# Later, split scheduling of the mixer constants: one merged mask load, then the constant arithmetic, both moved from early in the first FFN to a later point in the weight stream

A Trainium2 kernel in Tile, reviewed for correctness before it was run.

## The reference

~~~python
import jax, jax.numpy as jnp
from jax import lax
import numpy as np
D_MODEL = 2048
BATCH = 1
SEQ = 256
DEPTH = 1
EPS = 1e-6
A_HEADS = 16
A_KV_HEADS = 4
A_HEAD_DIM = 64
A_WIDTH = A_HEADS * A_HEAD_DIM
A_KV_WIDTH = A_KV_HEADS * A_HEAD_DIM
WINDOW = 128
BLOCK = 128
ROT_DIM = A_HEAD_DIM // 4
ROPE_THETA = 500000.0
B_HEADS = 8
B_KEY_DIM = 128
B_VAL_DIM = 128
B_KEY_WIDTH = B_HEADS * B_KEY_DIM
B_WIDTH = B_HEADS * B_VAL_DIM
CHUNK = 64
FF_DIM = 5632
PLE_DIM = 256
SPLITS = (A_WIDTH, A_KV_WIDTH, A_KV_WIDTH, B_KEY_WIDTH, B_KEY_WIDTH, B_WIDTH, B_WIDTH, D_MODEL, D_MODEL)
IN_DIM = A_WIDTH + 2 * A_KV_WIDTH + 2 * B_KEY_WIDTH + 2 * B_WIDTH + 2 * D_MODEL
kernel_name = "hybrid_swa_sink_hgrn2_macaron_ple"
def rmsnorm(x, w):
    x32 = x.astype(jnp.float32)
    y = x32 * lax.rsqrt(jnp.mean(x32 * x32, axis=-1, keepdims=True) + EPS)
    return (y * w.astype(jnp.float32)).astype(x.dtype)
def swiglu(h, w_gate, w_up, w_down):
    return (jax.nn.silu(h @ w_gate) * (h @ w_up)) @ w_down
def partial_rope(t, positions):
    t32 = t.astype(jnp.float32)
    rot, rest = t32[..., :ROT_DIM], t32[..., ROT_DIM:]
    inv_freq = jnp.power(jnp.float32(ROPE_THETA), -jnp.arange(0, ROT_DIM, 2, dtype=jnp.float32) / ROT_DIM)
    ang = positions.astype(jnp.float32)[..., None] * inv_freq
    cos, sin = jnp.cos(ang)[:, :, None, :], jnp.sin(ang)[:, :, None, :]
    x1, x2 = rot[..., :ROT_DIM // 2], rot[..., ROT_DIM // 2:]
    out = jnp.concatenate([x1 * cos - x2 * sin, x2 * cos + x1 * sin, rest], axis=-1)
    return out.astype(t.dtype)
def sliding_window_attention(q, k, v, sinks):
    b, s = q.shape[0], q.shape[1]
    nb = s // BLOCK
    g = A_HEADS // A_KV_HEADS
    qb = q.reshape(b, nb, BLOCK, A_KV_HEADS, g, A_HEAD_DIM)
    kb = k.reshape(b, nb, BLOCK, A_KV_HEADS, A_HEAD_DIM)
    vb = v.reshape(b, nb, BLOCK, A_KV_HEADS, A_HEAD_DIM)
    def with_prev(t):
        prev = jnp.pad(t[:, :-1], ((0, 0), (1, 0), (0, 0), (0, 0), (0, 0)))
        return jnp.concatenate([prev, t], axis=2)
    kk, vv = with_prev(kb), with_prev(vb)
    scale = A_HEAD_DIM ** -0.5
    scores = jnp.einsum('bnqhgd,bnkhd->bnhgqk', qb, kk).astype(jnp.float32) * scale
    qi = jnp.arange(BLOCK)[:, None]
    kj = jnp.arange(2 * BLOCK)[None, :]
    dist = qi + BLOCK - kj
    blk = jnp.arange(nb)[:, None, None]
    allowed = (dist >= 0) & (dist < WINDOW) & ((blk > 0) | (kj >= BLOCK))
    scores = jnp.where(allowed[None, :, None, None], scores, -jnp.inf)
    sink = sinks.astype(jnp.float32).reshape(A_KV_HEADS, g)[None, None, :, :, None, None]
    m = jnp.maximum(jnp.max(scores, axis=-1, keepdims=True), sink)
    e = jnp.exp(scores - m)
    denom = jnp.sum(e, axis=-1, keepdims=True) + jnp.exp(sink - m)
    probs = (e / denom).astype(v.dtype)
    o = jnp.einsum('bnhgqk,bnkhd->bnqhgd', probs, vv)
    return o.reshape(b, s, A_WIDTH)
def hgrn2_chunk_step(state, inp):
    q, k, v, log_f = inp
    cum = jnp.cumsum(log_f, axis=2)
    causal = jnp.tril(jnp.ones((CHUNK, CHUNK), dtype=bool))
    diff = cum[:, :, :, None, :] - cum[:, :, None, :, :]
    decay = jnp.exp(jnp.where(causal[None, None, :, :, None], diff, -jnp.inf))
    scores = jnp.einsum('bhtd,bhsd,bhtsd->bhts', q, k, decay)
    o = scores @ v + jnp.einsum('bhtd,bhde->bhte', q * jnp.exp(cum), state)
    last = cum[:, :, -1:, :]
    new_state = jnp.exp(last[:, :, 0, :])[..., None] * state + jnp.einsum('bhsd,bhse->bhde', k * jnp.exp(last - cum), v)
    return new_state, o
def hgrn2(q_pre, f_pre, i_in, lb):
    b, s = q_pre.shape[0], q_pre.shape[1]
    nc = s // CHUNK
    f32 = f_pre.astype(jnp.float32)
    q = jax.nn.silu(q_pre.astype(jnp.float32))
    log_f = jnp.logaddexp(jnp.log(lb), jnp.log1p(-lb) + jax.nn.log_sigmoid(f32))
    k = (1.0 - lb) * jax.nn.sigmoid(-f32)
    v = i_in.astype(jnp.float32)
    def to_chunks(t):
        return t.reshape(b, nc, CHUNK, B_HEADS, t.shape[-1]).transpose(1, 0, 3, 2, 4)
    state0 = jnp.zeros((b, B_HEADS, B_KEY_DIM, B_VAL_DIM), jnp.float32)
    _, o = lax.scan(hgrn2_chunk_step, state0, (to_chunks(q), to_chunks(k), to_chunks(v), to_chunks(log_f)))
    return o.transpose(1, 0, 3, 2, 4).reshape(b, s, B_HEADS, B_VAL_DIM)
def setup_inputs(seed: int = 0) -> dict:
    key = jax.random.key(seed)
    ks = jax.random.split(key, 24)
    def nrm(k, shape, fan_in):
        return jax.random.normal(k, shape, jnp.float32) * fan_in ** -0.5
    def gain(k, shape):
        return 1.0 + 0.02 * jax.random.normal(k, shape, jnp.float32)
    return {
        "x": jax.random.normal(ks[0], (BATCH, SEQ, D_MODEL), jnp.float32),
        "p": jax.random.normal(ks[1], (DEPTH, BATCH, SEQ, PLE_DIM), jnp.float32),
        "positions": jnp.broadcast_to(jnp.arange(SEQ, dtype=jnp.int32), (BATCH, SEQ)),
        "ffn1_norm": gain(ks[2], (DEPTH, D_MODEL)),
        "ffn1_w_gate": nrm(ks[3], (DEPTH, D_MODEL, FF_DIM), D_MODEL),
        "ffn1_w_up": nrm(ks[4], (DEPTH, D_MODEL, FF_DIM), D_MODEL),
        "ffn1_w_down": nrm(ks[5], (DEPTH, FF_DIM, D_MODEL), FF_DIM),
        "mix_norm": gain(ks[6], (DEPTH, D_MODEL)),
        "w_in": nrm(ks[7], (DEPTH, D_MODEL, IN_DIM), D_MODEL),
        "attn_sinks": 0.5 * jax.random.normal(ks[8], (DEPTH, A_HEADS), jnp.float32),
        "hgrn_lower_bound": 0.1 * jax.random.normal(ks[9], (DEPTH + 1, B_KEY_WIDTH), jnp.float32),
        "hgrn_norm": gain(ks[10], (DEPTH, B_WIDTH)),
        "w_up_a": nrm(ks[11], (DEPTH, A_WIDTH, D_MODEL), A_WIDTH),
        "w_up_b": nrm(ks[12], (DEPTH, B_WIDTH, D_MODEL), B_WIDTH),
        "w_out": nrm(ks[13], (DEPTH, D_MODEL, D_MODEL), D_MODEL),
        "ffn2_norm": gain(ks[14], (DEPTH, D_MODEL)),
        "ffn2_w_gate": nrm(ks[15], (DEPTH, D_MODEL, FF_DIM), D_MODEL),
        "ffn2_w_up": nrm(ks[16], (DEPTH, D_MODEL, FF_DIM), D_MODEL),
        "ffn2_w_down": nrm(ks[17], (DEPTH, FF_DIM, D_MODEL), FF_DIM),
        "ple_norm": gain(ks[18], (DEPTH, D_MODEL)),
        "ple_w_gate": nrm(ks[19], (DEPTH, D_MODEL, D_MODEL), D_MODEL),
        "ple_w_proj": nrm(ks[20], (DEPTH, PLE_DIM, D_MODEL), PLE_DIM),
        "final_norm": gain(ks[21], (D_MODEL,)),
    }
def reference(x, p, positions, ffn1_norm, ffn1_w_gate, ffn1_w_up, ffn1_w_down, mix_norm, w_in,
              attn_sinks, hgrn_lower_bound, hgrn_norm, w_up_a, w_up_b, w_out, ffn2_norm,
              ffn2_w_gate, ffn2_w_up, ffn2_w_down, ple_norm, ple_w_gate, ple_w_proj, final_norm):
    b, s = x.shape[0], x.shape[1]
    offsets = np.cumsum(SPLITS)[:-1].tolist()
    lb_all = jnp.cumsum(jax.nn.softmax(hgrn_lower_bound.astype(jnp.float32), axis=0), axis=0)
    for l in range(DEPTH):
        h = rmsnorm(x, ffn1_norm[l])
        x = x + 0.5 * swiglu(h, ffn1_w_gate[l], ffn1_w_up[l], ffn1_w_down[l])
        h = rmsnorm(x, mix_norm[l])
        proj = h @ w_in[l]
        q_a, k_a, v_a, q_b, f_b, i_b, og_b, gate_a, gate_b = jnp.split(proj, offsets, axis=-1)
        q_a = partial_rope(q_a.reshape(b, s, A_HEADS, A_HEAD_DIM), positions)
        k_a = partial_rope(k_a.reshape(b, s, A_KV_HEADS, A_HEAD_DIM), positions)
        v_a = v_a.reshape(b, s, A_KV_HEADS, A_HEAD_DIM)
        out_a = sliding_window_attention(q_a, k_a, v_a, attn_sinks[l])
        lb = lb_all[l].reshape(B_HEADS, B_KEY_DIM)
        o_b = hgrn2(q_b.reshape(b, s, B_HEADS, B_KEY_DIM), f_b.reshape(b, s, B_HEADS, B_KEY_DIM),
                    i_b.reshape(b, s, B_HEADS, B_VAL_DIM), lb)
        o_b = rmsnorm(o_b, hgrn_norm[l].reshape(B_HEADS, B_VAL_DIM)).astype(x.dtype)
        out_b = (o_b * jax.nn.silu(og_b.reshape(b, s, B_HEADS, B_VAL_DIM))).reshape(b, s, B_WIDTH)
        merged = jax.nn.sigmoid(gate_a) * (out_a @ w_up_a[l]) + jax.nn.sigmoid(gate_b) * (out_b @ w_up_b[l])
        x = x + merged @ w_out[l]
        h = rmsnorm(x, ffn2_norm[l])
        x = x + 0.5 * swiglu(h, ffn2_w_gate[l], ffn2_w_up[l], ffn2_w_down[l])
        g = jax.nn.sigmoid(rmsnorm(x, ple_norm[l]) @ ple_w_gate[l])
        x = x + g * (p[l].astype(x.dtype) @ ple_w_proj[l])
    return rmsnorm(x, final_norm)
_drawn_inputs = setup_inputs
def setup_inputs(seed=0):
    import zlib
    import numpy as np
    out = dict(_drawn_inputs(seed))
    spreads = {}
    factors = {'ffn1_norm': 6.663,
     'mix_norm': 6.206,
     'attn_sinks': 200.0,
     'hgrn_lower_bound': 8.0,
     'hgrn_norm': 24.31,
     'ffn2_norm': 25.191,
     'ple_norm': 200.0,
     'final_norm': 21.088,
     'p': 3.05,
     'ple_w_gate': 13.026,
     'ple_w_proj': 3.04}
    for name, (base, spread) in spreads.items():
        noise = np.random.default_rng([zlib.crc32(name.encode()), seed]).standard_normal(out[name].shape)
        drawn = base * np.exp(spread * noise) if base else spread * noise
        out[name] = __import__('jax').numpy.asarray(drawn.astype(out[name].dtype))
    for name, factor in factors.items():
        out[name] = (out[name] * factor).astype(out[name].dtype)
    return out
~~~

## The kernel before

This version passed the check below.

Parts that the change does not touch are left out, as marked.

~~~python
import math
from contextlib import ExitStack
import numpy as np
import concourse.bass as bass
import concourse.tile as tile
from concourse import mybir
from concourse._compat import with_exitstack
F32 = mybir.dt.float32
F32R = mybir.dt.float32r
I32 = mybir.dt.int32
U8 = mybir.dt.uint8
AF = mybir.ActivationFunctionType
ALU = mybir.AluOpType
AX = mybir.AxisListType
P = 128
D = 2048
S = 256
KC = D // P
FF = 5632
EPS = 1e-6
LEVELS = (1, 2, 4, 8, 16, 32, 64)
AHEAD = 4
LEAD = 3
ACTS = 23
PRIO = 3000
class Weights:
    def __init__(self, tc, pool, order, aps):
# ... lines 28 to 35 left out
        self.queues = [[], []]
    def later(self, n, fn):
        self.delayed.append([n, fn])
    def pump(self):
        for d in self.delayed:
# ... lines 41 to 54 left out
    def tile(self, tag, i, bufs, dt=F32R):
        return self.pool.tile([P, 1024], dt, tag=tag, name=f"{tag}{i}", bufs=bufs)
    def load(self, parts=1):
# ... lines 58 to 71 left out
        with self.tc.high_priority(offset=PRIO if i > 12 else 0):
            raw = self.raws[i] = self.tile("raw", i, 8, F32)
# ... lines 74 to 77 left out
    def prep(self, parts=1):
# ... lines 79 to 85 left out
        with self.tc.high_priority(offset=PRIO if i > 12 else 0):
# ... lines 87 to 96 left out
            hi, lo = self.tile("whi", i, 5), self.tile("wlo", i, 5)
# ... lines 98 to 116 left out
FF_SLICES = (((0, 3), (0, 2)), ((3, 5), (2, 4)), ((5, 7), (4, 6)), ((7, 9), (6, 8)), ((9, 11), (8, 11)))
PATTERN = {1: "PSPS", 2: "SPSP"}
MIX = (
# ... lines 120 to 122 left out
GATES = ((0, 1), (), (2,), (3,))
def weight_order():
    order = []
    def add(name, *idx):
        order.append((name, tuple(idx)))
    def block(name, nb, kg1=8, kg0=0):
        for kg in range(kg0, kg1):
# ... lines 130 to 168 left out
def decoder_layer(ctx: ExitStack, tc: tile.TileContext, io, out):
    nc = tc.nc
    const = ctx.enter_context(tc.tile_pool(name="const", bufs=1))
    sb = ctx.enter_context(tc.tile_pool(name="sb", bufs=1))
    psum = ctx.enter_context(tc.tile_pool(name="psum", bufs=1, space=bass.MemoryType.PSUM))
    def acc(name):
        return psum.tile([P, 512], F32, tag="acc", name=name, bufs=4)
    def misc(shape, name):
        return psum.tile(shape, F32, tag="misc", name=name, bufs=4)
# ... lines 178 to 181 left out
    def atile(shape=(P, 2, 2, S), dt=F32R, name="act"):
        return sb.tile(list(shape), dt, tag="act", name=uid(name), bufs=ACTS)
    def etile(shape=(P, 512), name="e"):
        return sb.tile(list(shape), F32, tag="e", name=uid(name), bufs=4)
    def gtile(shape=(P, 2, S), name="g"):
        return sb.tile(list(shape), F32, tag="g", name=uid(name), bufs=3)
    ident = const.tile([P, P], F32, name="ident")
    vecs = const.tile([P, 72], F32, name="vecs")
    ones = const.tile([P, P], F32, name="ones")
    nhalf = const.tile([P, 4], F32, name="nhalf")
    nc.gpsimd.memset(nhalf, -0.5)
    nc.gpsimd.memset(ones, 1.0)
    warm = const.tile([P, 4], F32, name="warm")
    nc.scalar.activation(warm, nhalf, AF.Silu)
    nc.scalar.dma_start(vecs, io["vecs"])
    gains = {n: vecs[:, i * KC:(i + 1) * KC] for i, n in enumerate(("ffn1", "mix", "ffn2", "ple"))}
    hgain = vecs[:, 64:72]
    x = [[sb.tile([P, 512], F32, tag=f"x{t}{nb}", name=f"x{t}{nb}") for nb in range(4)] for t in range(2)]
    W = Weights(tc, sb, weight_order(), io)
    def new_hT(stage):
        return [atile(name=f"hT{stage}") for _ in range(8)]
    def split_scaled(dst, src, g, vector=False):
        if vector:
# ... lines 205 to 211 left out
    def inv_rms(ss, stage):
        r = const.tile([P, ss.shape[1]], F32, name=f"rstd{stage}")
# ... lines 214 to 217 left out
    def broadcast_cols(r, stage):
# ... lines 219 to 223 left out
        rB = sb.tile([P, S], F32, tag="rB", name=f"rB{stage}", bufs=1)
# ... lines 225 to 284 left out
    def scaled_parts(A, q, s, gain, kind):
# ... lines 286 to 288 left out
        if kind == "P":
            A[q] = [atile(name="ap") for _ in range(2)]
            for kp in range(2):
                pt = transposed(xs, kp, "tx")
                for c in range(2):
                    f = 4 * q + 2 * kp + c
                    split_scaled(A[q][kp][:, c], pt[:, c], gain[:, f:f + 1])
            return
        full = [atile([P, 4, 2, P], F32, name="af") for _ in range(2)]
        quarter = full[0].rearrange("p (k c) t n -> p k c t n", k=2)
        for kp in range(2):
            pt = transposed(xs, kp, "tx")
            for c in range(2):
                f = 4 * q + 2 * kp + c
                nc.scalar.activation(quarter[:, kp, c], pt[:, c].rearrange("p (t n) -> p t n", t=2), AF.Copy, scale=gain[:, f:f + 1])
        a11, a21, a12, a22 = (quarter[:, k, :, t] for k in range(2) for t in range(2))
        a5, a6, a7, a3 = (full[1][:, i] for i in range(4))
        for o, u, v in ((a5, a21, a22), (a6, a11, a5), (a7, a21, a11), (a3, a12, a6)):
            nc.vector.tensor_tensor(o, u, v, op=ALU.subtract)
        parts = []
        for i in range(2):
            hi, lo = (atile([P, 4, 2, P], name="as") for _ in range(2))
            nc.scalar.copy(hi, full[i])
            nc.vector.tensor_tensor(lo, full[i], hi.bitcast(F32), op=ALU.subtract)
            parts.append((hi, lo))
        (rh, rl), (ch, cl) = parts
        raw = lambda k, t: lambda c: (rh[:, 2 * k + c, t], rl[:, 2 * k + c, t])
        mix = lambda i: lambda c: (ch[:, i, c], cl[:, i, c])
        A[q] = (raw(0, 0), raw(1, 0), mix(3), mix(1), mix(2), mix(0), raw(1, 1))
    def strassen_group(first, second, A, pattern, silu):
        banks = {}
        done = {}
        P1, P2, Q3, Q6, Q7, Q5, P4, PE_ = range(8)
        def bank(i):
            if i not in banks:
                banks[i] = (acc if i < 4 else misc)(*((uid("ps"),) if i < 4 else ([P, 512], uid("ps"))))
            return banks[i]
        for i in range(7):
            bank(i)
        def todo(i):
            return 6 * pattern.count("S") * (i < 7) + 12 * pattern.count("P") * (i in (P2, Q3, P4, PE_))
        def mm(i, stat, mov):
            done[i] = done.get(i, 0) + 1
            nc.tensor.matmul(bank(i), stat, mov, start=done[i] == 1, stop=done[i] == todo(i))
        def tt(out, b, other, op=ALU.add):
            nc.vector.tensor_tensor(out, banks[b], other, op=op)
        def evict():
            while steps and all(done.get(b) == todo(b) for b in steps[0][0]):
                with tc.high_priority(offset=PRIO + 1000):
                    steps.pop(0)[1]()
        g, u, tmp = (atile([P, 2, 512], F32, name="ff") for _ in range(3))
        p1, v2 = tmp[:, 0], tmp[:, 1]
        steps = {
            "p1": ((P1,), lambda: nc.scalar.copy(p1, banks[P1])),
            "g0": ((P1, P2), lambda: (tt(g[:, 0], P2, p1), silu(g, 0))),
            "v2": ((P1, Q6), lambda: tt(v2, Q6, p1, ALU.subtract)),
            "v3": ((Q6, Q7), lambda: tt(g[:, 1], Q7, v2)),
            "w": ((Q6, Q5), lambda: tt(u[:, 0], Q5, v2)),
            "v4": ((Q7, Q5), lambda: tt(u[:, 1], Q5, g[:, 1])),
            "g1": ((P4, Q5), lambda: (tt(g[:, 1], P4, g[:, 1], ALU.subtract), silu(g, 1))),
            "u0": ((Q3, Q5), lambda: tt(u[:, 0], Q3, u[:, 0])),
            "u1": ((PE_, Q5), lambda: tt(u[:, 1], PE_, u[:, 1])),
        }
        by_end = "p1 g0 v2 v3 w v4 u0 u1 g1" if pattern[-1] == "S" else "p1 v2 v3 w v4 g0 g1 u0 u1"
        steps = [steps[k] for k in by_end.split()]
        for q, kind in enumerate(pattern):
            if kind == "S":
                for role in range(7):
                    hi, lo = (v.rearrange("p (c n) -> p c n", c=2) for v in W.next(("S", first, second, q, role)))
                    for c in range(2):
                        sh, sl = A[q][role](c)
                        mm(role, sh, hi[:, c])
                        mm(role, sl, hi[:, c])
                    for c in range(2):
                        mm(role, A[q][role](c)[0], lo[:, c])
                    evict()
            else:
                for k in range(2):
                    for (name, nb), (b0, b1) in ((first, (P2, P4)), (second, (Q3, PE_))):
                        hi, lo = (v.rearrange("p (c n) -> p c n", c=2) for v in W.next((name, (2 * q + k, nb))))
                        for c in range(2):
                            for t, b in enumerate((b0, b1)):
                                tok = slice(t * P, (t + 1) * P)
                                mm(b, A[q][k][:, c, 0, tok], hi[:, c])
                                mm(b, A[q][k][:, c, 1, tok], hi[:, c])
                        for c in range(2):
                            for t, b in enumerate((b0, b1)):
                                mm(b, A[q][k][:, c, 0, t * P:(t + 1) * P], lo[:, c])
                        evict()
        assert not steps
        return g, u
    def ffn(n, A, hT, r_of, on_block):
        stat = lambda k: hT[k // 2][:, k % 2]
        acts, es = {}, {}
        def to_act(c, kp):
            acts[2 * c + kp] = at = atile()
            transpose_split(at, [es[c][:, t] for t in range(2)], kp)
        for (a, b), (da, db) in FF_SLICES:
            for c in range(a, b):
                gate, up = f"ffn{n}_gate", f"ffn{n}_up"
                if n == 1 and c == 0:
                    pg = block_a(gate, c, stat)
                    e = es[c] = atile([P, 2, 512], F32, name="ff")
                    for t in range(2):
                        nc.scalar.copy(e[:, t], pg[t])
                    pu = block_a(up, c, stat)
                    r = r_of()
                    for t in range(2):
                        nc.scalar.activation(e[:, t], e[:, t], AF.Silu, scale=r[:, t:t + 1])
                        nc.vector.scalar_tensor_tensor(e[:, t], pu[t], r[:, t:t + 1], e[:, t], op0=ALU.mult, op1=ALU.mult)
                    continue
                def silu(g, t):
                    nc.scalar.activation(g[:, t], g[:, t], AF.Silu, scale=1.0 if n == 1 else r_of()[:, t:t + 1])
                e, u = strassen_group((gate, c), (up, c), A, PATTERN[n], silu)
                with tc.high_priority(offset=PRIO + 1000):
                    for t in range(2):
                        if n == 1:
                            nc.vector.tensor_tensor(e[:, t], u[:, t], e[:, t], op=ALU.mult)
                        else:
                            nc.vector.scalar_tensor_tensor(e[:, t], u[:, t], r_of()[:, t:t + 1], e[:, t], op0=ALU.mult, op1=ALU.mult)
                es[c] = e
            late = []
            for c in range(da, b):
                for kp in range(2):
                    if 2 * c + kp in acts:
                        continue
                    late.append(lambda c=c, kp=kp: to_act(c, kp))
            for i, fn in enumerate(late):
                if i < 2:
                    fn()
                else:
                    W.later(i - 1, fn)
            for nb in range(4):
                ps = block_a(f"ffn{n}_down", nb, lambda k: acts[k // 2 + 2 * da][:, k % 2], 2 * (db - da), 2 * da)
                for t in range(2):
                    nc.vector.scalar_tensor_tensor(x[t][nb], ps[t], 0.5, x[t][nb], op0=ALU.mult, op1=ALU.add)
                if db == 11:
                    on_block(nb)
    def next_stage(stage, gain):
        ss = const.tile([P, 2, 4], F32, name=f"ss{stage}")
        hT = new_hT(stage)
        r = []
        def chunks(nb, kp):
            pt = misc([P, 2, S], uid("tx"))
            for c in range(2):
                for t in range(2):
                    i = 2 * kp + c
                    nc.tensor.transpose(pt[:, c, t * P:(t + 1) * P], x[t][nb][:, i * P:(i + 1) * P], ident)
            for c in range(2):
                f = 4 * nb + 2 * kp + c
                split_scaled(hT[2 * nb + kp][:, c], pt[:, c], gain[:, f:f + 1])
        def on_block(nb):
            for kp in range(2):
                W.later(2 + kp, lambda kp=kp: chunks(nb, kp))
            for t in range(2):
                square_sum(ss[:, t, nb:nb + 1], x[t][nb])
            if nb == 3:
                r.append(inv_rms(ss, stage))
        return hT, on_block, r
    hT = new_hT("f1")
    ss = const.tile([P, 2, 4], F32, name="ssf1")
    def load_xt(i):
        xt = gtile(name="xt")
        nc.sync.dma_start(xt, io["xT"][:, 2 * i:2 * i + 2, :])
        for c in range(2):
            k = 2 * i + c
            split_scaled(hT[k // 2][:, k % 2], xt[:, c], gains["ffn1"][:, k:k + 1], vector=(c == 1 and i < 3))
    def load_in_order(dst, src):
        tc.keep_in_program_order(nc.sync.dma_start(dst, src))
    load_xt(0)
    W.prep(parts=2)
    load_xt(1)
    for i in range(2, 5):
        W.prep()
        load_xt(i)
    for i in range(5, 8):
        W.later(i - 4, lambda i=i: load_xt(i))
    def load_x(t, nb):
        load_in_order(x[t][nb], io["x"][t, nb])
        square_sum(ss[:, t, nb:nb + 1], x[t][nb])
    load_in_order(ident, io["ident"])
    for nb in range(4):
        for t in range(2):
            W.later(2 + nb, lambda t=t, nb=nb: load_x(t, nb))
    first = []
    def r_first():
        if not first:
            first.append(inv_rms(ss, "f1"))
        return first[0]
    lmask = const.tile([P, 8, 64], U8, name="lmask")
    pmask = const.tile([P, P], U8, name="pmask")
    cpT = const.tile([P, 2, P], F32, name="cpT")
    sink = const.tile([P, 16], F32, name="sink")
    neg = const.tile([P, 1], F32, name="neg")
    hlb = const.tile([P, 8, 2], F32, name="hlb")
    pos = const.tile([P, 2], I32, name="pos")
    freq = const.tile([P, 8], F32, name="freq")
    lb = const.tile([P, 8], F32, name="lb")
    omlb = const.tile([P, 8], F32, name="omlb")
    cs = const.tile([P, 2, 2, 16], F32, name="cs")
    def mix_constants():
        for t_, n_ in ((cpT, "cpT"), (sink, "sink"), (hlb, "hlb"), (pos, "pos"), (freq, "freq")):
            load_in_order(t_, io[n_])
        nc.gpsimd.memset(neg, -3.0e38)
        wide = atile([P, 512], I32, name="wide")
        load_in_order(wide, io["masks"][:, 0:512])
        nc.vector.tensor_copy(lmask.rearrange("p a s -> p (a s)"), wide)
        wide = atile([P, P], I32, name="wide")
        load_in_order(wide, io["masks"][:, 512:640])
        nc.vector.tensor_copy(pmask, wide)
        lmx = const.tile([P, 8], F32, name="lmx")
        nc.vector.tensor_tensor(lmx, hlb[:, :, 0], hlb[:, :, 1], op=ALU.max)
        nc.vector.tensor_tensor(hlb, hlb, lmx.unsqueeze(2).to_broadcast([P, 8, 2]), op=ALU.subtract)
        nc.scalar.activation(hlb, hlb, AF.Exp)
        nc.vector.tensor_tensor(lmx, hlb[:, :, 0], hlb[:, :, 1], op=ALU.add)
        nc.vector.reciprocal(lmx, lmx)
        nc.vector.tensor_tensor(lb, hlb[:, :, 0], lmx, op=ALU.mult)
        nc.vector.tensor_scalar(omlb, lb, -1.0, 1.0, op0=ALU.mult, op1=ALU.add)
        ang = const.tile([P, 2, 8], F32, name="ang")
        rnd = const.tile([P, 2, 8], F32, name="rnd")
        big = const.tile([P, 2, 8], F32, name="big")
        part = const.tile([P, 2, 8], F32, name="part")
        posf = const.tile([P, 2], F32, name="posf")
        nc.vector.tensor_copy(posf, pos)
        for t in range(2):
            nc.vector.tensor_scalar(ang[:, t], freq, posf[:, t:t + 1], None, op0=ALU.mult)
        two_pi = 2.0 * math.pi
        pieces = []
        rest = two_pi
        for _ in range(5):
            m, e = math.frexp(rest)
            p_ = math.ldexp(math.floor(m * 128) / 128, e)
            pieces.append(p_)
            rest -= p_
        pieces.append(float(np.float32(rest)))
        magic = 12582912.0
        def turns(dst, src, mul):
            nc.vector.tensor_scalar(dst, src, 1.0 / (two_pi * mul), magic, op0=ALU.mult, op1=ALU.add)
            nc.vector.tensor_scalar(dst, dst, -magic, None, op0=ALU.add)
        def less(a, src, n, mul, i):
            nc.vector.scalar_tensor_tensor(a, n, -pieces[i] * mul, src, op0=ALU.mult, op1=ALU.add)
        turns(big, ang, 4096.0)
        for i in range(4):
            less(part, part if i else ang, big, 4096.0, i)
        turns(rnd, part, 1.0)
        for of_big, i in ((1, 0), (1, 1), (1, 2), (0, 0), (0, 1), (1, 3), (0, 2), (1, 4), (0, 3), (1, 5), (0, 4), (0, 5)):
            less(ang, ang, big if of_big else rnd, 4096.0 if of_big else 1.0, i)
        turns(rnd, ang, 1.0)
        for i in range(6):
            less(ang, ang, rnd, 1.0, i)
        pi_lim = 3.1415925
        nc.vector.tensor_scalar(ang, ang, pi_lim, -pi_lim, op0=ALU.min, op1=ALU.max)
        nc.vector.scalar_tensor_tensor(rnd, ang, -1.0, ang, op0=ALU.mult, op1=ALU.max)
        nc.vector.tensor_scalar(rnd, rnd, -1.0, math.pi / 2, op0=ALU.mult, op1=ALU.add)
        for t in range(2):
            nc.scalar.activation(cs[:, t, 0, 0:8], rnd[:, t], AF.Sin)
            nc.scalar.activation(cs[:, t, 1, 0:8], ang[:, t], AF.Sin)
            nc.vector.tensor_copy(cs[:, t, :, 8:16], cs[:, t, :, 0:8])
    W.later(60, mix_constants)
    mhT, on_block, mrs = next_stage("mx", gains["mix"])
    A1 = {}
    for q in range(4):
        W.later(7 + q, lambda q=q: scaled_parts(A1, q, r_first(), gains["ffn1"], PATTERN[1][q]))
    ffn(1, A1, hT, r_first, on_block)
    hT = mhT
    mr = mrs[0]
    rB = []
    W.later(4, lambda: rB.append(broadcast_cols(mr, "mx")))
    mov_h = lambda k: hT[k // 2][:, k % 2]
    def nat(ps, func=AF.Copy):
        d = atile([P, 2, 512], F32, name="nat")
        for t in range(2):
            nc.scalar.activation(d[:, t], ps[t], func, scale=mr[:, t:t + 1])
        return d
    vb, og = {}, {}
    out_b = [None] * 4
    out_a = [None] * 4
    def rope(q, t, heads):
        v = q.rearrange("p (h d) -> p h d", d=64)[:, 0:heads, 0:16]
        tmp = gtile([P, 2, 8, 16], name="rope")
        for i in range(2):
            nc.vector.tensor_tensor(tmp[:, i, 0:heads], v, cs[:, t, i].unsqueeze(1).to_broadcast([P, heads, 16]), op=ALU.mult)
        nc.vector.tensor_tensor(v[:, :, 0:8], tmp[:, 0, 0:heads, 0:8], tmp[:, 1, 0:heads, 8:16], op=ALU.subtract)
        nc.vector.tensor_tensor(v[:, :, 8:16], tmp[:, 0, 0:heads, 8:16], tmp[:, 1, 0:heads, 0:8], op=ALU.add)
    kvn = []
    kT = []
    def kv_block(ps):
        kds = []
        both = nat(ps)
        for t in range(2):
            n = both[:, t]
            kvn.append(n)
            rope(n, t, 4)
            kd = etile([P, 4, 2, 64], name="kd")
            nc.vector.tensor_copy(kd, n[:, 0:256].rearrange("p (h d) -> p h d", d=64).unsqueeze(2).to_broadcast([P, 4, 2, 64]))
            kds.append(kd)
        yield
        yield
        k2 = atile(dt=F32, name="kT")
        kT.extend(k2[:, i] for i in range(2))
        for t in range(2):
            pt = misc([P, 4, P], uid("kt"))
            for g in range(4):
                nc.tensor.transpose(pt[:, g], kds[t][:, g].rearrange("p a d -> p (a d)"), ident)
            for i in range(2):
                nc.scalar.copy(kT[i][:, :, t * P:(t + 1) * P], pt[:, 2 * i:2 * i + 2])
            yield
    def q_block(ps, j):
        both = nat(ps)
        ns = [both[:, t] for t in range(2)]
        for t in range(2):
            rope(ns[t], t, 8)
        yield
        yield
        q2 = atile(dt=F32, name="qT")
        qT = [q2[:, i] for i in range(2)]
        for t in range(2):
            pt = misc([P, 4, P], uid("qt"))
            for i in range(4):
                nc.tensor.transpose(pt[:, i], ns[t][:, i * P:(i + 1) * P], ident)
            for i in range(2):
                nc.scalar.copy(qT[i][:, :, t * P:(t + 1) * P], pt[:, 2 * i:2 * i + 2])
            yield
        for i in range(2):
            for t in range(2):
                W.queues[1].append(attend(qT[i], 2 * j + i, t))
    def attend(qT, g, t):
        if t == 0:
            out_a[g] = atile(name="oa")
        s = etile([P, 4, P], name="s")
        tok = slice(t * P, (t + 1) * P)
        n = P * (t + 1)
        banks = [misc([P, 2, S], uid("sc")) for _ in range(2)]
        for j in range(2):
            for par in range(2):
                part = slice(par * 64, par * 64 + 64)
                nc.tensor.matmul(banks[par][:, j, 0:n], qT[part, j, tok], kT[g // 2][part, g % 2, 0:n], start=True, stop=True)
        for par in range(2):
            sp = s[:, par::2]
            ps = banks[par]
            nc.scalar.copy(sp, ps[:, :, t * P:t * P + P])
            other = ps[:, :, 0:P] if t else neg.unsqueeze(1).to_broadcast([P, 2, P])
            nc.vector.copy_predicated(sp, pmask.unsqueeze(1).to_broadcast([P, 2, P]), other)
        st = sb.tile([P, 4, 4], F32, tag="stat", name=uid("st"), bufs=4)
        snk = sink[:, 4 * g:4 * g + 4]
        mx, sm, es = st[:, 0], st[:, 1], st[:, 2]
        nc.vector.tensor_reduce(mx, s, axis=AX.X, op=ALU.max)
        nc.vector.scalar_tensor_tensor(mx, mx, 0.125, snk, op0=ALU.mult, op1=ALU.max)
        nc.vector.tensor_tensor(es, snk, mx, op=ALU.subtract)
        nc.vector.tensor_scalar(mx, mx, -1.0, None, op0=ALU.mult)
        for hh in range(4):
            nc.scalar.activation(s[:, hh], s[:, hh], AF.Exp, scale=0.125, bias=mx[:, hh:hh + 1], accum_out=sm[:, hh:hh + 1])
        nc.scalar.activation(es, es, AF.Exp)
        nc.vector.tensor_tensor(sm, sm, es, op=ALU.add)
        nc.vector.reciprocal(sm, sm)
        nc.vector.tensor_tensor(s, s, sm.unsqueeze(2).to_broadcast([P, 4, P]), op=ALU.mult)
        yield
        yield
        yield
        pt = misc([P, 4, P], uid("pt"))
        for hh in range(4):
            nc.tensor.transpose(pt[:, hh], s[:, hh], ident)
        cur = gtile([P, 4, P], name="cur")
        if t == 0:
            nc.scalar.copy(cur, pt)
        else:
            prev = gtile([P, 4, P], name="prev")
            nc.vector.tensor_tensor(cur, pt, cpT[:, 0].unsqueeze(1).to_broadcast([P, 4, P]), op=ALU.mult)
            nc.vector.tensor_tensor(prev, pt, cpT[:, 1].unsqueeze(1).to_broadcast([P, 4, P]), op=ALU.mult)
        yield
        yield
        po = misc([P, 2, P], uid("po"))
        col = slice(256 + g * 64, 256 + g * 64 + 64)
        for par in range(2):
            dst = po[par * 64:par * 64 + 64]
            nc.tensor.matmul(dst, kvn[t][:, col], cur[:, par::2], start=True, stop=(t == 0))
            if t == 1:
                nc.tensor.matmul(dst, kvn[0][:, col], prev[:, par::2], start=False, stop=True)
        for pr in range(2):
            o = out_a[g][:, pr]
            nc.scalar.copy(o[:, 0, tok], po[:, pr])
            nc.vector.tensor_tensor(o[:, 1, tok], po[:, pr], o[:, 0, tok].bitcast(F32), op=ALU.subtract)
    sTs = {}
    def hgrn_scores(z, j):
        zf, zq = z[:, 0], z[:, 1]
        zs = atile(dt=F32, name="zs")
        zp = zs[:, 0]
        sg = etile([P, 2, S], name="sg")
        nc.scalar.activation(zp, zf, AF.Sigmoid)
        nc.scalar.activation(zf, zf, AF.Sigmoid, scale=-1.0)
        nc.scalar.activation(sg, zq, AF.Sigmoid)
        nc.vector.tensor_tensor(zq, zq, sg, op=ALU.mult)
        for i in range(2):
            h = slice(2 * j + i, 2 * j + i + 1)
            nc.vector.tensor_scalar(zp[:, i], zp[:, i], omlb[:, h], lb[:, h], op0=ALU.mult, op1=ALU.add)
            nc.vector.tensor_scalar(zf[:, i], zf[:, i], omlb[:, h], None, op0=ALU.mult)
        k, q, f = (v.rearrange("p a s -> p (a s)") for v in (zf, zq, zp))
        sc = sb.tile([P, 4, 64], F32, tag="sc", name=uid("sc"), bufs=2)
        sT = zs[:, 1].rearrange("p a (b c) -> p (a b) c", c=P)
        sX = sb.tile([P, 2, P], F32, tag="sX", name=uid("sX"), bufs=4)
        sTs[j] = (sT, sX)
        nc.gpsimd.memset(sc, 0.0)
        nc.gpsimd.memset(sT[64:128], 0.0)
        yield
        yield
        yield
        for li in range(-1, len(LEVELS)):
            l = LEVELS[li] if li >= 0 else 1
            ps = misc([P, 4, 64], uid("lv"))
            for i in range(4):
                if l < 64:
                    for a in range(2):
                        c = slice(i * P + a * 64, i * P + a * 64 + 64)
                        nc.tensor.matmul(ps[a * 64:a * 64 + 64, i], k[:, c], q[:, c], start=True, stop=True)
                else:
                    c = i * P
                    nc.tensor.matmul(ps[0:64, i], k[:, c:c + 64], q[:, c + 64:c + P], start=True, stop=True)
            if l < 64:
                nc.vector.copy_predicated(sc, lmask[:, li + 1].unsqueeze(1).to_broadcast([P, 4, 64]), ps)
            else:
                nc.scalar.copy(sT[0:64, :, 64:P], ps[0:64])
            if li < 0:
                nc.vector.tensor_tensor(q, q, f, op=ALU.mult)
            else:
                half = lambda v, u: v.rearrange("p (n u l) -> p n u l", u=2, l=l)[:, :, u, :]
                n = 512 // (2 * l)
                tot = [half(f, u)[:, :, l - 1:l] for u in range(2)]
                nc.vector.tensor_tensor(half(k, 0), half(k, 0), tot[1].to_broadcast([P, n, l]), op=ALU.mult)
                nc.vector.tensor_tensor(half(q, 1), half(q, 1), tot[0].to_broadcast([P, n, l]), op=ALU.mult)
                if l < 64:
                    nc.vector.tensor_tensor(tot[1], tot[1], tot[0], op=ALU.mult)
            yield
        for a in range(2):
            c = slice(a * 64, a * 64 + 64)
            nc.scalar.copy(sT[c, :, c], sc[c])
        ps = misc([P, 2, P], uid("lx"))
        for i in range(2):
            c = i * S
            nc.tensor.matmul(ps[:, i], k[:, c:c + P], q[:, c + P:c + S], start=True, stop=True)
        nc.scalar.copy(sX, ps)
    def hgrn_out(j):
        sT, sX = sTs.pop(j)
        po = misc([P, 4, P], uid("ho"))
        nb = j // 2
        col = [slice(((2 * j + i) % 4) * P, ((2 * j + i) % 4) * P + P) for i in range(2)]
        for i in range(2):
            nc.tensor.matmul(po[:, 2 * i], sT[:, 2 * i], vb[nb][:, 0, col[i]], start=True, stop=True)
            nc.tensor.matmul(po[:, 2 * i + 1], sT[:, 2 * i + 1], vb[nb][:, 1, col[i]], start=True, stop=False)
            nc.tensor.matmul(po[:, 2 * i + 1], sX[:, i], vb[nb][:, 0, col[i]], start=False, stop=True)
        o = etile([P, 4, P], name="ho")
        ss = sb.tile([P, 4], F32, tag="hss", name=uid("hss"), bufs=2)
        for i in range(4):
            nc.scalar.activation(o[:, i], po[:, i], AF.Square, accum_out=ss[:, i:i + 1])
        nc.vector.tensor_scalar(ss, ss, 1.0 / P, EPS, op0=ALU.mult, op1=ALU.add)
        nc.gpsimd.tensor_tensor(ss, ss, nhalf, op=ALU.pow)
        for i in range(4):
            nc.vector.scalar_tensor_tensor(o[:, i], po[:, i], ss[:, i:i + 1], og[nb][:, i % 2, col[i // 2]], op0=ALU.mult, op1=ALU.mult)
        yield
        yield
        yield
        pt = misc([P, 2, S], uid("hp"))
        for i in range(4):
            nc.tensor.transpose(pt[:, i // 2, (i % 2) * P:(i % 2) * P + P], o[:, i], ident)
        out_b[j] = atile(name="ob")
        for i in range(2):
            h = 2 * j + i
            split_scaled(out_b[j][:, i], pt[:, i], hgain[:, h:h + 1])
    for what, j in MIX:
        if what == "fq":
            z = atile(dt=F32, name="z")
            for i in range(2):
                pf = chunk_b("w_f", 2 * j + i, mov_h)
                pq = chunk_b("w_q", 2 * j + i, mov_h)
                evac_b(z[:, 0, i], pf, rB[0])
                evac_b(z[:, 1, i], pq, rB[0])
            W.queues[0].append(hgrn_scores(z, j))
        elif what == "i":
            vb[j] = nat(block_a("w_i", j, mov_h))
# ... lines 767 to 769 left out
        elif what == "kv":
            W.queues[1].append(kv_block(block_a("w_kv", j, mov_h)))
        elif what == "q":
            W.queues[1].append(q_block(block_a("w_qa", j, mov_h), j))
    mT = {}
    sga, sgb = {}, {}
    ss2 = const.tile([P, 2, 4], F32, name="ssf2")
    A2, scale2, left2 = {}, [], []
    def on_block(nb):
        for t in range(2):
            square_sum(ss2[:, t, nb:nb + 1], x[t][nb])
        if nb == 2:
            s3 = const.tile([P, 2], F32, name="s3")
            v3 = const.tile([P, 2], F32, name="v3")
# ... lines 784 to 788 left out
            for q in range(3):
                W.later(1 + 2 * q, lambda q=q: scaled_parts(A2, q, s3, gains["ffn2"], PATTERN[2][q]))
        if nb == 3:
            r = inv_rms(ss2, "f2")
            nc.vector.tensor_tensor(r, r, scale2[1], op=ALU.mult)
            left2.append(r)
            W.later(2, lambda: scaled_parts(A2, 3, scale2[0], gains["ffn2"], PATTERN[2][3]))
    for nb in range(4):
        for g in GATES[nb]:
# ... lines 798 to 810 left out
        for kp in range(2):
            mT[2 * nb + kp] = m = atile(name="mT")
            W.later(3 + kp, lambda m=m, e=e, kp=kp: transpose_split(m, e, kp))
    for nb in range(4):
        ps = block_a("w_out", nb, lambda k: mT[k // 2][:, k % 2])
# ... lines 816 to 820 left out
    praw = gtile(name="praw")
    nc.scalar.dma_start(praw, io["pT"])
    pT = atile(name="pT")
    for c in range(2):
        split(pT[:, c], praw[:, c])
    fn = []
    for i in range(2):
        f_ = atile([P, 2, 512], F32, name="fn")
        for c in range(2):
            nc.scalar.dma_start(f_[:, c], io["fn"][:, (2 * i + c) * 512:(2 * i + c + 1) * 512])
            fn.append(f_[:, c])
    ss = const.tile([P, 2, 5], F32, name="ssend")
    hstat = lambda k: hT[k // 2][:, k % 2]
# ... lines 834 to 850 left out
    for j in range(8):
        hi, lo = W.next(("ple_gate", (j, 3)))
        pieces.append([v.rearrange("p (c n) -> p c n", c=2) for v in (hi, lo)])
        if j < 4:
            for c in range(2):
# ... lines 856 to 879 left out
def _masks():
# ... lines 881 to 883 left out
    for l in LEVELS:
        lm.append((s // (2 * l) == t // (2 * l)) & (s % (2 * l) < l) & (t % (2 * l) >= l))
    lm = np.concatenate(lm + [i[None, :] > i[:, None]], axis=1).astype(np.int32)
    cp = np.stack([i[:, None] <= i[None, :], i[:, None] > i[None, :]], 1).astype(np.float32)
    return lm, cp
def _layout(a):
# ... lines 890 to 917 left out
    d["fn"] = np.broadcast_to(a["final_norm"][None, :], (P, D))
    d["masks"], d["cpT"] = _masks()
    d["ident"] = np.eye(P, dtype=np.float32)
    d["freq"] = np.broadcast_to(
# ... lines 922 to 924 left out
def kernel(**inputs):
    import concourse.bacc as _bacc
    from concourse.bass_utils import run_bass_kernel_spmd as _run
    nc = _bacc.Bacc("TRN2", target_bir_lowering=False, num_devices=1)
    arrays, io = {}, {}
    for name, arr in _layout(inputs).items():
        arrays[f"in_{name}"] = arr
        io[name] = nc.dram_tensor(f"in_{name}", arr.shape, mybir.dt.from_np(arr.dtype), kind="ExternalInput").ap()
    out = nc.dram_tensor("out_0", (S, D), F32, kind="ExternalOutput").ap()
    with tile.TileContext(nc) as tc:
        decoder_layer(tc, io, out)
    r = _run(nc, [arrays], core_ids=[0])
    return r.results[0]["out_0"].reshape(1, S, D)
~~~

## The change

The constants for rope, the attention masks and the HGRN lower bound are not needed until the mixer, so their DMAs and their Vector and Scalar work are moved away from the busy opening of the first FFN. The loads are issued in one step and the arithmetic twenty weight steps later, so the arithmetic does not wait on fresh DMAs. The two mask transfers become one 640-column load into a single staging tile, from which both uint8 masks are cast.

~~~diff
--- before.py
+++ after.py
@@ -485,18 +485,18 @@
     freq = const.tile([P, 8], F32, name="freq")
     lb = const.tile([P, 8], F32, name="lb")
     omlb = const.tile([P, 8], F32, name="omlb")
     cs = const.tile([P, 2, 2, 16], F32, name="cs")
-    def mix_constants():
+    wides = []
+    def load_mix_constants():
         for t_, n_ in ((cpT, "cpT"), (sink, "sink"), (hlb, "hlb"), (pos, "pos"), (freq, "freq")):
             load_in_order(t_, io[n_])
         nc.gpsimd.memset(neg, -3.0e38)
-        wide = atile([P, 512], I32, name="wide")
-        load_in_order(wide, io["masks"][:, 0:512])
-        nc.vector.tensor_copy(lmask.rearrange("p a s -> p (a s)"), wide)
-        wide = atile([P, P], I32, name="wide")
-        load_in_order(wide, io["masks"][:, 512:640])
-        nc.vector.tensor_copy(pmask, wide)
+        wides.append(atile([P, 640], I32, name="wide"))
+        load_in_order(wides[0], io["masks"])
+    def mix_constants():
+        nc.vector.tensor_copy(lmask.rearrange("p a s -> p (a s)"), wides[0][:, 0:512])
+        nc.vector.tensor_copy(pmask, wides[0][:, 512:640])
         lmx = const.tile([P, 8], F32, name="lmx")
         nc.vector.tensor_tensor(lmx, hlb[:, :, 0], hlb[:, :, 1], op=ALU.max)
         nc.vector.tensor_tensor(hlb, hlb, lmx.unsqueeze(2).to_broadcast([P, 8, 2]), op=ALU.subtract)
         nc.scalar.activation(hlb, hlb, AF.Exp)
@@ -543,9 +543,10 @@
         for t in range(2):
             nc.scalar.activation(cs[:, t, 0, 0:8], rnd[:, t], AF.Sin)
             nc.scalar.activation(cs[:, t, 1, 0:8], ang[:, t], AF.Sin)
             nc.vector.tensor_copy(cs[:, t, :, 8:16], cs[:, t, :, 0:8])
-    W.later(60, mix_constants)
+    W.later(370, load_mix_constants)
+    W.later(390, mix_constants)
     mhT, on_block, mrs = next_stage("mx", gains["mix"])
     A1 = {}
     for q in range(4):
         W.later(7 + q, lambda q=q: scaled_parts(A1, q, r_first(), gains["ffn1"], PATTERN[1][q]))
~~~

## The check

The check is the build for the chip, then a run in the instruction-level simulator with its race detector on. The run must end, and the outputs must be finite and agree with the reference within bounds. The ways it can end:

A. it passes
B. a data race: two accesses to the same memory (SBUF, PSUM or DRAM) that nothing orders, a PSUM bank conflict among them
C. a semaphore race: a wait that different increments can meet, or an increment or clear that is not ordered with a wait and can change what the wait sees
D. deadlock or hang: instructions wait on each other for ever, whether the build finds the cycle, the simulator stops, or the run times out
E. NaN or inf turns up in an output or on the way
F. wrong values: finite, but they differ from the reference by more than the check allows
G. a read of memory that was never written or still holds another tile's data, or an access out of bounds
H. the build refuses the kernel: no space, an operand or instruction that the hardware rules do not allow, or a check of the builder such as low-precision accumulation
I. the chip stops the program with an error

## The review, before the run

**Position in the stream (most doubtful).** Nothing links `mix_constants` to its readers except trace order. Tile derives dependencies from the order of instructions, so the write must be traced before the first read. The old code used `W.later(60, mix_constants)`. The new code uses 370 and 390, both registered just before `ffn(1, ...)`.

The body of `pump` is not shown, but its users fit one tick per `W.next`.
- - `W.later(i - 1, fn)` delivers `acts[2]` in time for the third down weight.
- `load_xt(5..7)` sits at ticks 1 to 3.
- The A1 quarters come at ticks 7 to 10, before block 1 starts after tick 16.

Weight steps in the first FFN:
- Block 0, plain gate and up: 8 + 8 = 16.
- Blocks 1 to 10 with `PATTERN[1] = "PSPS"`: each P takes 2 × 2 = 4 and each S takes 7, so 22 per block and 220 in all.
- Down: 22 row groups over the five slices, times 4 column blocks, is 88.

The total is 324. Tick 370 is therefore 46 steps into the mixer, and tick 390 is 66 steps in.

**First readers.** The mixer has these steps:
- four `fq` items of four `chunk_b` calls. A 2048 × 128 weight fills two 1024-column tiles, so each item is 8 steps;
- two `i`, two `og`, one `kv` and two `q` blocks of 8 each.

That is 88 steps. Only `i` and `og` need no constants, 32 steps at most. Whatever the omitted `MIX` order is, a `kv`, `q` or `fq` item finishes by about step 40, and its generator is queued at once.
- `hgrn_scores` reads `omlb` and `lb` before its first yield, and `lmask` soon after.
- `kv_block` calls `rope`, which reads `cs`, before its first yield.
- `attend` reads `pmask`, `neg`, `sink` and `cpT`.

So `lb`, `omlb` or `cs` is read about 25 steps or more before `mix_constants` is traced. These are `const` tiles with no other writer. Tile would order the later write after the read, which does not help. The reader gets a tile that was never written.

**Could the count be wrong?** The change would be safe if the FFN had about 390 or more ticks. With every quarter Strassen it would be 16 + 280 + 88 = 384, or 11 × 28 + 88 = 396 if block 0 were included. The shown pattern is half plain, so neither holds. A pump that ticks twice per weight would also rescue it, but the one-step spacing of the other `later` calls argues against that.

**Queue budget.** Four `hgrn_scores` take about 12 ticks each and four `hgrn_out` about 4 each, roughly 64 in series. `GATES` suggests about 32 steps between the mixer and the first use of `out_b`. Starting HGRN only after step 66 leaves about 54.

**Staging tile.** `[P, 640]` int32 is smaller than the 1024-word `act` slot. `wides.append` runs at 370 and `wides[0]` is read at 390, so there is no Python index error. The slices `0:512` and `512:640` match the old loads and the `_masks` layout of 8 × 64 + 128. Safe.

**Slot pressure.** `wide` now holds one of 23 `act` slots for 20 ticks, and its DMA is kept in program order on the sync queue. If it lands in the mixer it competes with `mhT`, `z`, `zs`, `nat` and the outputs. A stall there is a smaller deadlock risk.

**Loads against arithmetic.** `hlb`, `pos` and `freq` are written by DMA at 370 and read at 390. Tile sees these dependencies and inserts the waits. Safe.

**Numerics, dtypes, PSUM.** The arithmetic is unchanged, the uint8 casts are the same, and no bank or accumulation group is touched. Safe.

**Least trust:** `W.later(390, mix_constants)` measured against the 324 steps of the first FFN. The remaining doubt is how the fault is reported: an unwritten read, a builder refusal, or NaN.

A 0.17, B 0.01, C 0.01, D 0.08, E 0.07, F 0.03, G 0.53, H 0.09, I 0.01

Forecast: G

## The result

The version read memory that it had not written, or went out of bounds.

~~~text
RuntimeError: Attempt to read data for sbuf tensor omlb_157 (id: 54) accessed memory that's uninitialized
~~~

## The repair

A later version passed the same check. Against the failing version:

~~~diff
--- before.py
+++ after.py
@@ -538,20 +538,20 @@
             less(ang, ang, rnd, 1.0, i)
         pi_lim = 3.1415925
         nc.vector.tensor_scalar(ang, ang, pi_lim, -pi_lim, op0=ALU.min, op1=ALU.max)
         nc.vector.scalar_tensor_tensor(rnd, ang, -1.0, ang, op0=ALU.mult, op1=ALU.max)
         nc.vector.tensor_scalar(rnd, rnd, -1.0, math.pi / 2, op0=ALU.mult, op1=ALU.add)
         for t in range(2):
             nc.scalar.activation(cs[:, t, 0, 0:8], rnd[:, t], AF.Sin)
             nc.scalar.activation(cs[:, t, 1, 0:8], ang[:, t], AF.Sin)
             nc.vector.tensor_copy(cs[:, t, :, 8:16], cs[:, t, :, 0:8])
-    W.later(370, load_mix_constants)
-    W.later(390, mix_constants)
+    W.later(290, load_mix_constants)
+    W.later(308, mix_constants)
     mhT, on_block, mrs = next_stage("mx", gains["mix"])
     A1 = {}
     for q in range(4):
         W.later(7 + q, lambda q=q: scaled_parts(A1, q, r_first(), gains["ffn1"], PATTERN[1][q]))
     ffn(1, A1, hT, r_first, on_block)
     hT = mhT
     mr = mrs[0]
     rB = []
     W.later(4, lambda: rB.append(broadcast_cols(mr, "mx")))
~~~

## Why

**The fault.** The two delays decide where the constants enter the program:

`W.later(370, load_mix_constants)`
`W.later(390, mix_constants)`

`mix_constants` is the only shown writer of `omlb`, through `nc.vector.tensor_scalar(omlb, lb, -1.0, 1.0, op0=ALU.mult, op1=ALU.add)`. The shown readers are the two `tensor_scalar` lines in `hgrn_scores`, which stand before its first `yield`.

Tile derives the data dependencies of an instruction from those traced before it. If the read is traced first, no earlier write exists for it to wait on. The later write is then held until after the read.

**The arithmetic.** The body of `pump` is not shown, so one tick per weight pair is an inference from how `later` is used. On that reading, the first FFN has these steps:

- Column block 0 takes 8 + 8 = 16.
- Blocks 1 to 10 use `"PSPS"`, which costs 4 + 7 + 4 + 7 = 22 each, or 220.
- The down projections take 22 row groups × 4 column blocks = 88.

That makes 324. Tick 390 therefore falls 66 steps into the mixer.

One `fq` item takes 4 `chunk_b` calls of 2 weight tiles, which is 8 steps. It is then queued by `W.queues[0].append(hgrn_scores(z, j))`. If `MIX` begins with `fq`, `omlb` is wanted from about tick 332.

Even if all 32 steps of `i` and `og` come first, some item that reads a constant is queued by about tick 364. The tool names the tile for which this came true: "sbuf tensor omlb_157 (id: 54) accessed memory that's uninitialized". `omlb` is a `const` tile with its own space, and in the lines shown nothing else writes it.

**The repair.** Only the two delays change, to `W.later(290, load_mix_constants)` and `W.later(308, mix_constants)`. The last slice of the down projection has 6 × 4 = 24 steps, so by the same count it covers ticks 301 to 324. The arithmetic is thus traced inside it, about 16 steps before the mixer starts.

Every mixer reader now follows the write in trace order, and Tile inserts the waits. This cures the fault rather than silencing the check, because the reads now have a producer.

The line that removes this message is the one with 308, since it moves the write of `omlb`. The line with 290 must move too: `mix_constants` uses `wides[0]`, which `load_mix_constants` appends. It also traces the DMAs of `hlb`, `pos` and `freq`, which the arithmetic reads.

**What has nothing to do with it.** The single `[P, 640]` mask load, the `wides` list and the split into two functions remain unchanged in the passing version. The rope arithmetic and the mask casts are also the same.

**What the evidence does not settle.**
- The exact deadline is unknown. The runs show that 308 is early enough and 390 is too late.
- The order of `MIX` is not shown.
- The run stopped at its first bad read. Whether `cs`, `pmask`, `sink`, `neg` or `cpT` were also read early is not shown.

## On a chip

By the code, yes: the read is traced before the write and Tile keeps that order, so the affected `hgrn_scores` calls would scale the gates and keys with whatever bytes lay in `omlb` and `lb`. The likely result is wrong output with no error raised. This rests on the code alone and was not run on a chip.

## The review in hindsight

The review was right in both cause and letter. The deciding step was to turn the delay into a program position: 16 + 220 + 88 = 324 steps for the first FFN, so that 390 lies 66 steps into the mixer. It then bounded the first reader without knowing the order of `MIX`: only `i` and `og` can be processed without the constants. It also named `omlb` and `lb` in `hgrn_scores` as read before the first yield, and the tool named `omlb`.

One threshold was loose. The review says the change "would be safe if the FFN had about 390 or more ticks". By its own count no mixer item finishes in fewer than 8 steps, so about 382 would already do, or about 350 if `i` and `og` came first. By that count the all-Strassen figure of 384, which the review set aside because the pattern is half plain, would have been early enough. The conclusion stands because 324 is below all of these.

The paragraph "Queue budget" rests on guessed rates for `GATES` and the generators. It adds little to the count.

## What to carry to other kernels

When setup work is deferred by a count of steps, convert the count into a position in the program and compare it with the first reader in trace order. Include readers hidden in generators that run up to their first `yield`. Tile makes a read wait for a write that was traced before it; a write traced later is merely placed behind the read. A delay tied to a loop's length should be rechecked against that length, and it should land before the consuming phase begins.
